# A change to a kernel

A Trainium2 kernel in raw Bass. Each change is traced through the code before it is run; then its result is given, and at the end why.

## The inputs

From the reference program:

~~~python
D_MODEL = 1024
BATCH = 1
SEQ = 256
DEPTH = 2
DEC_BATCH = 8
DEC_SEQ = 4
PAST_LEN = 256
PAGE_SIZE = 128
N_HEADS = 8
HEAD_DIM = D_MODEL // N_HEADS
IDX_HEADS = 8
IDX_DIM = 64
IDX_TOPK = 256
IDX_QBLOCK = 64
ATTN_SCALE = HEAD_DIM ** -0.5
ATTN_SPLITS = (N_HEADS * HEAD_DIM,
               2 * N_HEADS * HEAD_DIM,
               3 * N_HEADS * HEAD_DIM,
               3 * N_HEADS * HEAD_DIM + IDX_HEADS * IDX_DIM,
               3 * N_HEADS * HEAD_DIM + IDX_HEADS * IDX_DIM + IDX_DIM)
ATTN_IN = 3 * N_HEADS * HEAD_DIM + IDX_HEADS * IDX_DIM + IDX_DIM + IDX_HEADS
GM_CHUNK = 128
GM_WIDTH = D_MODEL
GM_GROUPS = 8
GM_GROUP_DIM = GM_WIDTH // GM_GROUPS
D_FF = 2816
N_EXPERTS = 8
TOP_K_EXPERTS = 2
D_FF_EXPERT = 3584
N_ATTN_LAYERS = (DEPTH + 1) // 2
N_GMLP_LAYERS = DEPTH // 2
EPS = 1e-6
NEG = -1e30
kernel_name = 'dsa_gmlp_hybrid_step'
~~~

The reference program's inputs, by name, type and shape:

~~~text
x_prompt: float32 [1, 256, 1024]
x_sample: float32 [8, 4, 1024]
cache_k: float32 [1, 20, 128, 8, 128]
cache_v: float32 [1, 20, 128, 8, 128]
cache_kidx: float32 [1, 20, 128, 64]
page_table: int32 [8, 2]
norm_mix: float32 [2, 1024]
norm_ffn: float32 [2, 1024]
attn_w_in: float32 [1, 1024, 3656]
attn_g_q: float32 [1, 128]
attn_g_k: float32 [1, 128]
attn_g_kidx: float32 [1, 64]
attn_w_out: float32 [1, 1024, 1024]
gm_w_in: float32 [1, 1024, 2048]
gm_ln_g: float32 [1, 1024]
gm_ln_b: float32 [1, 1024]
gm_w_s: float32 [1, 8, 128, 128]
gm_b_s: float32 [1, 8, 128]
gm_w_out: float32 [1, 1024, 1024]
ffn_w_gate: float32 [1, 1024, 2816]
ffn_w_up: float32 [1, 1024, 2816]
ffn_w_down: float32 [1, 2816, 1024]
moe_w_router: float32 [1, 1024, 8]
moe_w_gate: float32 [1, 8, 1024, 3584]
moe_w_up: float32 [1, 8, 1024, 3584]
moe_w_down: float32 [1, 8, 3584, 1024]
~~~

## The kernel

This version passes the check below. Parts that the changes do not touch are left out, as marked.

~~~python
import itertools
from contextlib import ExitStack
import concourse.bass as bass
from concourse import mybir
from concourse.alu_op_type import AluOpType as ALU
F32 = mybir.dt.float32
F32R = mybir.dt.float32r
I32 = mybir.dt.int32
ACT = mybir.ActivationFunctionType
AX = mybir.AxisListType
P = 128
D = 1024
# ... lines 13 to 15 left out
NS = NSEQ * TS
T = NP + NS
ROWS = [P, P, NS]
H, HD = 8, 128
# ... lines 20 to 26 left out
E = 8
CH = 512
NCH = DFE // CH
# ... lines 30 to 33 left out
MARK = -3e38
MARKED = -2e38
SCALE = HD ** -0.5
MAXBLK = (T + P - 1) // P
ITEMS = E * MAXBLK
FAR = 1000.0
V_AT = 11
QU = 4
WRING = 4
NV = 5
WD = 3
GATE, UP, DOWN = range(3)
# ... lines 46 to 56 left out
class Bank:
    def __init__(self, banks, full, freed):
        self.banks, self.full_sem, self.freed_sem = banks, full, freed
# ... lines 60 to 63 left out
    def ap(self, name):
        return self.banks[self.index[name] % len(self.banks)]
# ... lines 66 to 78 left out
def build(nc, a, out):
    ctx = ExitStack()
    def sem(name):
        return ctx.enter_context(nc.semaphore(name))
    def sb(name, shape, dt=F32, stack=None):
        return (stack or ctx).enter_context(nc.sbuf_tensor(name, shape, dt))
    def both(name, shape, stack=None):
        with ExitStack() as under:
            bits12 = sb(name + "_r", shape, F32R, stack=under)
        return sb(name, shape, stack=stack), bits12
# ... lines 89 to 105 left out
    iota = sb("iota", [P, P])
# ... lines 107 to 201 left out
    moe = ExitStack()
    wqh = sb("wqh", [P, NH, HALF], F32R, stack=moe)
    assert NH * HALF >= 2 * KD * T + 1024
    htok = sb("htok", [P, 5, D], F32R, stack=moe)
    sel = sb("sel", [P, 3, E], stack=moe)
    slot_of = sb("slot_of", [P, 3, ITEMS + 1], stack=moe)
    comb = sb("comb", [P, 3, ITEMS + 1], stack=moe)
    cnt_i = sb("cnt_i", [1, 1], I32, stack=moe)
    pick = sb("pick", [P, 3, P], F32R, stack=moe)
    pickT = sb("pickT", [P, 3 * P], F32R, stack=moe)
    xgh = sb("xgh", [P, KD, P], F32R, stack=moe)
    xgl = sb("xgl", [P, KD, P], F32R, stack=moe)
    ysb, ysbh = both("ysbh", [P, D], moe)
    xgr, ysbl = both("ysbl", [P, D], moe)
    heTh = sb("heTh", [P, CH], F32R, stack=moe)
    route = ExitStack()
    lg = sb("lg", [P, 3, 2 * E], stack=route)
    wk = sb("wk", [P, 3, 2 * E], stack=route)
    r8 = sb("r8", [P, 3, 8], stack=route)
    l8 = sb("l8", [P, 3, 8], stack=route)
    ex = sb("ex", [P, 3, E], stack=route)
    cden = sb("cden", [P, 3, 4], stack=route)
    pos = sb("pos", [P, 3, E], stack=route)
    cnt = sb("cnt", [P, 8], stack=route)
    route.close()
    heTl = sb("heTl", [P, CH], F32R, stack=moe)
    he = sb("he", [P, CH], stack=moe)
    xtok = sb("xtok", [P, 3, D], stack=moe)
    router_only = ExitStack()
    uT = sb("uT", [P, KD, T], stack=router_only)
    squares = sb("squares", [P, 3, CH], stack=router_only)
    wr = sb("wr", [P, KD, E], stack=router_only)
    wrg = sb("wrg", [P, KD, NS], stack=router_only)
# ... lines 235 to 250 stand in the diff
    a_full, a_act, a_dve = sem("a_full"), sem("a_act"), sem("a_dve")
    b_full, b_act, b_dve = sem("b_full"), sem("b_act"), sem("b_dve")
    A = Bank(banks[0:6], a_full, {"act": a_act, "dve": a_dve})
    B = Bank(banks[6:8], b_full, {"act": b_act, "dve": b_dve})
    w_in = [sem(f"w_in{i}") for i in range(RING)]
    x_in = [sem(f"x_in{i}") for i in range(3)]
    par_in, pt_in, kip_in, gm_in, wr_in, ws_in = (sem(n) for n in
        ("par_in", "pt_in", "kip_in", "gm_in", "wr_in", "ws_in"))
    const, zeros, chain, achain, pchain = (sem(n) for n in ("const", "zeros", "chain", "achain", "pchain"))
    sq_act, sq_dve, root, h_ready = (sem(n) for n in ("sq_act", "sq_dve", "root", "h_ready"))
    par_ok, kisq_ok, kiroot, kiT_ok, kip2_ok, kieps_ok = (sem(n) for n in ("par_ok", "kisq_ok", "kiroot", "kiT_ok", "kip2_ok", "kieps_ok"))
    hg_ready = sem("hg_ready")
    score_ok, masked, smask_ok, selw_ok = (sem(n) for n in ("score_ok", "masked", "smask_ok", "selw_ok"))
    qsq, qroot, qk_ok = (sem(n) for n in ("qsq", "qroot", "qk_ok"))
    neg_ok, exp_ok, p_ok = (sem(n) for n in ("neg_ok", "exp_ok", "p_ok"))
    kt_free, part_used = sem("kt_free"), sem("part_used")
    v_head, v_tail, v_used, o_used = (sem(n) for n in ("v_head", "v_tail", "v_used", "o_used"))
    pair_ok, stat_zero, stat_head = (sem(n) for n in ("pair_ok", "stat_zero", "stat_head"))
    qz_ok = sem("qz_ok")
    stored, kv_stored = sem("stored"), sem("kv_stored")
    ln_ok, lnroot, ws_ok, wsS_ok = (sem(n) for n in ("ln_ok", "lnroot", "ws_ok", "wsS_ok"))
    mk_ok, mix_ok, ln_bad = (sem(n) for n in ("mk_ok", "mix_ok", "ln_bad"))
    moe_zero, neg_m1, ex_ok, sel_ok, items_ok = (sem(n) for n in ("moe_zero", "neg_m1", "ex_ok", "sel_ok", "items_ok"))
    d_head, d_tail, p_tail, d_used = (sem(n) for n in ("d_head", "d_tail", "p_tail", "d_used"))
    h_head, h_tail, hh_head, hh_tail = (sem(n) for n in ("h_head", "h_tail", "hh_head", "hh_tail"))
    q_head, q_tail, q_used = sem("q_head"), sem("q_tail"), sem("q_used")
    usq_ok, usum_ok, r_ok, rk_ok, silu_ok, prod_ok, gelu_ok = (sem(n) for n in
        ("usq_ok", "usum_ok", "r_ok", "rk_ok", "silu_ok", "prod_ok", "gelu_ok"))
    late_ok = sem("late_ok")
    y_half = sem("y_half")
    hs_ok = sem("hs_ok")
    ss_zero, ss_ok, ssum_ok, rroot, uT_ok, wrg_ok = (sem(n) for n in
# ... lines 283 to 292 stand in the diff
    SCORES = {3 + g: g for g in range(6)}
    NU = 6
    unit_tile = [0, 0, 1, 1, 1, 1]
    unit_heads = [range(0, 4), range(4, 8), range(0, 2), range(2, 4), range(4, 6), range(6, 8)]
# ... lines 297 to 324 left out
    for half in range(2):
# ... lines 326 to 328 left out
        for half in range(2):
# ... lines 330 to 365 left out
    for half in range(2):
# ... lines 367 to 386 left out
        for half in range(2):
# ... lines 388 to 409 left out
        last = min(4 * i + 3, NFB - 1)
        stream += [(("fg", i), A.full(("fg", last))), (("fu", i), A.full(("fu", last)))]
    for half in range(2):
        for part in range(3):
# ... lines 414 to 428 left out
    for half in range(2):
# ... lines 430 to 433 left out
    for half in range(2):
        for part in range(3):
            quarters += [(("fd", half, part), "rows", q) for q in range(min(8, NFB - 8 * part) // 2)]
    for half in range(2):
# ... lines 438 to 460 left out
    def of_pair(g, pg, e, part, bank=None):
# ... lines 462 to 478 left out
        return htok[NS * low:NS * low + NS, 4, :]
    def half_of(g, h, ring=ring):
        return ring[expert_slot(g)][:, HALF * h:HALF * h + HALF]
    def place(kind, c, h=1):
# ... lines 483 to 490 stand in the diff
    BASE = {q_used: U0, q_tail: U0, y_out: 2}
    def start_counters(engine, *sems):
        for s in sems:
            engine.sem_inc(s, BASE[s])
# ... lines 495 to 513 left out
    def _(sp):
# ... lines 515 to 518 left out
        for n, (name, _) in enumerate(stream):
# ... lines 520 to 523 left out
            if n == 3:
                sp.wait_ge(pt_in, 16)
                for j in range(NSEQ * PAGES):
                    pg = sp.value_load(pt_i[0:1, j:j + 1], min_val=0, max_val=n_pool - 1)
                    sp.dma_start(kip[:, j, 0, :], a["cache_kidx"][0][bass.ds(pg, 1), :, :].rearrange("o s d -> (o s) d"))\
# ... lines 529 to 600 left out
    def _(pool):
        done = [0]
        def link(ins):
            done[0] += 1
            ins.then_inc(pchain, 1)
            pool.wait_ge(pchain, done[0])
# ... lines 607 to 610 left out
        def select(t, op, fill, base, pattern, cm):
            return nc.gpsimd.affine_select(out=t, in_=t, compare_op=op, fill=fill, base=base, pattern=pattern,
                                           channel_multiplier=cm)
# ... lines 614 to 630 left out
        select(vmask3[:], ALU.is_ge, 0.0, TS - 1, [[0, TS], [TS, NSEQ]], -1).then_inc(const, 1)
        pool.wait_ge(kip_in, 16 * NSEQ * PAGES)
        nc.gpsimd.tensor_copy(kip[:, :, 1, :], kip[:, :, 0, :]).then_inc(kip2_ok, 1)
        def tail_of(n):
            pool.wait_ge(d_head, n + 1)
            nc.gpsimd.tensor_tensor(in_tile(n, ring_r), in_tile(n), its_heads(n).bitcast(F32), ALU.subtract)\
# ... lines 637 to 640 left out
        select(sc0[:], ALU.is_ge, NEG, 0, [[-1, P]], 1)
        select(sc1[:], ALU.is_ge, NEG, P, [[-1, NP]], 1).then_inc(masked, 1)
# ... lines 643 to 651 left out
        select(sc0[:], ALU.is_ge, NEG, 0, [[-1, P]], 1)
        select(sc1[:], ALU.is_ge, NEG, P, [[-1, NP]], 1).then_inc(masked, 1)
# ... lines 654 to 656 left out
        for part in range(2):
# ... lines 658 to 660 left out
        pool.sem_inc(pair_ok, 1)
# ... lines 662 to 664 left out
        pool.wait_ge(*A.freed(("wst", 1)))
        select(wsT[:], ALU.is_ge, 0.0, 0, [[0, 8], [1, P]], -1).then_inc(ws_ok, 1)
        memsets((upper[:], 1.0))
        select(upper[:], ALU.is_ge, 0.0, -1, [[1, P]], -1)
        nc.gpsimd.iota(iota[:], [[1, P]], base=0, channel_multiplier=0, allow_small_or_imprecise_dtypes=True)
# ... lines 670 to 683 stand in the diff
            for blk in range(1, MAXBLK):
                last = nc.gpsimd.tensor_scalar(slot_of[0:r, m, E * blk:E * blk + E], pos[0:r, m, :], -FAR - P * blk, None, ALU.add)
        link(last)
        nc.gpsimd.tensor_copy(slot_of[NS:2 * NS, 2, E:ITEMS], slot_of[0:NS, 2, E:ITEMS]).then_inc(late_ok, 1)
        pool.wait_ge(hoh_ok, 6)
        for m in range(3):
            pool.dma_start(x_rows[P * m + P:P * m + P + ROWS[m], :], token_rows(m, 0).bitcast(F32)).then_inc(x_set, 16)
        pool.dma_start(x_rows[0:P, :], token_rows(0, 0).bitcast(F32)).then_inc(xg_in, 16)
        pool.wait_ge(*A.freed(("ho", 2, 1)))
        pool.wait_ge(x_set, 16 * 3)
        for m in range(3):
            pool.dma_start(x_rows[P * m + P:P * m + P + ROWS[m], :], token_rows(m, 1).bitcast(F32), accum_op=ALU.add)\
                .then_inc(x_set, 16)
        pool.wait_ge(*A.freed(("xo", 2, 1)))
# ... lines 698 to 720 stand in the diff
        for m in range(3):
            pool.dma_start(xtok[0:ROWS[m], m, :], z_rows[P * m + P:P * m + P + ROWS[m], :]).then_inc(xtok_in, 16)
    @block.scalar
    def _(act):
        nonlocal N_STORED
        done = [0]
        def link(ins):
            done[0] += 1
            ins.then_inc(achain, 1)
            act.wait_ge(achain, done[0])
        def copy(dst, src):
            return nc.scalar.activation(dst, src, ACT.Copy)
        def store(dst, src):
            nonlocal N_STORED
            N_STORED += 1
            act.dma_start(dst, src).then_inc(stored, 16)
        split = [0]
        def heads_before(stop):
            while split[0] < stop:
                n = split[0]
                act.wait_ge(*arrived_at[quarters[n][0]])
                ahead, first = (WRING, 0) if n < F0 else (WD, F0)
                if n >= first + ahead:
                    act.wait_ge(d_used, n - ahead + 1)
# ... lines 745 to 750 left out
        start_counters(act, y_out)
        act.dma_start(xin[:, 0, :], x_prompt[0:P, :]).then_inc(x_in[0], 16)
        for r, w in enumerate((a["norm_mix"][0], a["norm_ffn"][0], a["norm_mix"][1], a["norm_ffn"][1])):
# ... lines 754 to 758 left out
        def raw_heads(n, name, chunks, dst):
# ... lines 760 to 795 left out
        nc.scalar.activation(rt[:], B.ap("kissq")[:, 0:T], ACT.Sqrt, scale=1.0 / P).then_inc(b_act, 1)
        def take_indexer(n):
# ... lines 798 to 806 left out
            elif n in SCORES:
# ... lines 808 to 810 left out
                nc.scalar.activation(rl[:, g, :], A.ap(("is", g))[:], ACT.Relu, scale=ID ** -0.5).then_inc(a_act, 1)
# ... lines 812 to 814 left out
        for n in range(17):
# ... lines 816 to 821 left out
            if n >= 1:
# ... lines 823 to 826 left out
                nc.scalar.activation(rt2[:, j % 2, :], B.ap(("qkn", j))[:, 0:T], ACT.Sqrt, bias=epst[:, 0:1],
                                     scale=1.0 / HD).then_inc(b_act, 1)
# ... lines 829 to 944 left out
        nc.scalar.activation(rk[0:NS, 2:3], sums[0:NS, T + 2 * E:T + 2 * E + 1], ACT.Sqrt, bias=epst[0:NS, 0:1],
                             scale=1.0 / D)
        nc.scalar.activation(rt[:], sums[:, 0:T], ACT.Sqrt, bias=epst[:, 0:1], scale=1.0 / D).then_inc(b_act, 1)
        for half in range(2):
            heads_before(GV0 + QU * half + QU + WD)
            for m in range(3):
# ... lines 951 to 953 left out
                nc.scalar.activation(gv[0:r, m, CH * half:CH * half + CH], A.ap(("gv", m, half))[0:r, :], ACT.Gelu,
                                     scale=rk[0:r, m:m + 1]).then_inc(a_act, 1)
# ... lines 956 to 978 left out
        for m in range(KD):
            heads_before(min(GO0 + m + 1 + WD, GO0 + KD))
            act.wait_ge(*A.freed(("go", m)))
            nc.scalar.activation(uT[:, m, :], xT[:, m, :], ACT.Copy, scale=gT[:, 24 + m:25 + m]).then_inc(uT_ok, 1)
# ... lines 983 to 991 left out
        nc.scalar.activation(rtok[:, 0:3], ss[:, 0, 0:3], ACT.Sqrt, bias=epst[:, 0:1], scale=1.0 / D).then_inc(rroot, 1)
# ... lines 993 to 996 left out
        for m in range(3):
            for half in range(2):
                act.wait_ge(*A.full(("ho", m, half)))
                r = ROWS[m]
                nc.scalar.activation(token_rows(m, 0)[:, CH * half:CH * half + CH], A.ap(("ho", m, half))[0:r, :], ACT.Copy,
                                     scale=rtok[0:r, m:m + 1]).then_inc(hoh_ok, 1)
        GA_BANK = [banks[7], banks[1]]
        def take_rows(n, bank, half):
            act.wait_ge(ro_full, n)
# ... lines 1006 to 1014 left out
        def silu(i, c):
            nc.scalar.activation(he[:], banks[c % NCH % 2][:], ACT.Silu).then_inc(sg_ok, 1)
        def take_heT(i, c, dst):
            act.wait_ge(t_full, i * NCH + (c + 1))
            copy(dst, banks[6][:]).then_inc(heTh_ok, 1)
# ... lines 1020 to 1022 left out
        act.wait_ge(moe_zero, 1)
        for half in range(2):
            take_rows(half + 1, banks[6 + half], half)
        for half in range(2):
            act.wait_ge(ga_full, half + 1)
            take_gathered(banks[6 + half], half)
# ... lines 1029 to 1038 left out
        last_item = act.value_load(cnt_i[0:1, 0:1], min_val=E - 1, max_val=ITEMS - 1)
        def act_body(i, tiles):
            halves = 2 * len(tiles)
            last = tiles is LAST
            for p in range(3, halves if last else halves + 3):
                head(i, HPRO + p)
                kind, c = BODY[p // 2 % PER_ITEM]
                if p < halves and tiles[p // 2][0] == DOWN and (p % 2 == 0 or tiles[p // 2] == LAST[-1] and last):
# ... lines 1047 to 1049 left out
                    if c < NCH - 1 or not last:
                        act.wait_ge(*after_half(i, place(GATE, c + 1)))
                        silu(i, c + 1)
                if p == TURN_PICK + 2 and last:
                    act.wait_ge(pg_full, 1)
                    copy(pickT[:, 0:T], banks[7][:, 0:T]).then_inc(pickT_ok, 1)
                if p in TAKE and not last:
                    half = TAKE[p]
                    act.wait_ge(*after_half(i, place(UP, NCH - 1, half)))
                    act.wait_ge(ga_full, i * 2 + (half + 3))
# ... lines 1060 to 1066 stand in the diff
                if last and half == 0:
                    act.wait_ge(y_half, 1)
                elif last:
                    act.wait_ge(*after_half(i, halves - 1))
# ... lines 1071 to 1077 stand in the diff
        act_body(last_item, LAST)
        for k in range(6):
            m, part = k % 3, slice(CH * (k // 3), CH * (k // 3) + CH)
            act.wait_ge(sc_ok, k + 1)
            store(rows_of(o_y, m)[:, part], xtok[0:ROWS[m], m, part])
        act.wait_ge(stored, 16 * N_STORED)
    @block.vector
    def _(dve):
        v = nc.vector
        done = [0]
        def link(ins):
            done[0] += 1
            ins.then_inc(chain, 1)
            dve.wait_ge(chain, done[0])
        split, turned = [F0], [KD]
        def tails_before(stop):
            while split[0] < stop:
                n = split[0]
                dve.wait_ge(d_head, n + 1)
                v.tensor_tensor(in_tile(n, ring_r), in_tile(n), its_heads(n).bitcast(F32), ALU.subtract)\
                 .then_inc(d_tail, 1)
                split[0] += 1
        def h_tail_of(c):
            turned[0] += 1
            dve.wait_ge(h_head, turned[0])
            v.tensor_tensor(hL_r[:, c, :], hL[:, c, :], hT_r[:, c, :].bitcast(F32), ALU.subtract).then_inc(h_tail, 1)
        def raw_tail(n, m, heads):
            turned[0] += 1
            dve.wait_ge(h_head, turned[0])
            v.scalar_tensor_tensor(out=hL_r[:, m, :], in0=xT[:, m, :], scalar=gT[:, 8 * n + m:8 * n + m + 1],
                                   in1=heads[:, m, :].bitcast(F32), op0=ALU.mult, op1=ALU.subtract).then_inc(h_tail, 1)
# ... lines 1109 to 1118 left out
        for c in range(KD):
# ... lines 1120 to 1122 left out
            v.tensor_scalar(hE[:, c, :], A.ap(("xt", c))[:, 0:T], gT[:, c:c + 1], None, ALU.mult).then_inc(hg_ready, 1)
# ... lines 1124 to 1148 left out
        for c in range(KD):
            v.tensor_tensor(hN[:, c, :], hE[:, c, :], rt[:], ALU.mult).then_inc(h_ready, 1)
# ... lines 1151 to 1155 left out
        v.tensor_scalar(wiT[:], A.ap("wi")[0:IH, 64:64 + NS], IH ** -0.5, None, ALU.mult).then_inc(a_dve, 1)
        dve.wait_ge(*A.full("ki"))
        for c in range(KD):
            dve.wait_ge(h_head, c + 1)
            v.tensor_tensor(hE_r[:, c, :], hN[:, c, :], hT_r[:, c, :].bitcast(F32), ALU.subtract).then_inc(h_tail, 1)
        dve.wait_ge(*B.freed("kissq"))
        link(v.reciprocal(rt[:], rt[:]))
        v.scalar_tensor_tensor(out=kiT[:], in0=A.ap("ki")[:, 0:T], scalar=gT[:, 34:35], in1=rt[:],
                               op0=ALU.mult, op1=ALU.mult).then_inc(a_dve, 1)
# ... lines 1165 to 1167 left out
        v.tensor_tensor(selw[:, 1, :], selm[:, 1, :], A.ap("wrep")[:, 0:NS], ALU.mult).then_inc(a_dve, 1)
# ... lines 1169 to 1195 left out
        def rounds():
# ... lines 1197 to 1209 left out
            v.tensor_scalar(sc0[:], sc0[:], MARKED, NEG, ALU.is_gt, ALU.mult).then_inc(smask_ok, 1)
            v.tensor_scalar(sc1[:], sc1[:], MARKED, NEG, ALU.is_gt, ALU.mult).then_inc(smask_ok, 1)
# ... lines 1212 to 1221 left out
        for n in range(16):
            dve.wait_ge(*B.freed(("qkn", n)))
            link(v.reciprocal(rt2[:, n % 2, :], rt2[:, n % 2, :]))
            dst, g = (qT, 32) if n < 8 else (kT, 33)
            v.scalar_tensor_tensor(out=dst[:, n % 8, :], in0=A.ap(("qk", n))[:, 0:T], scalar=gT[:, g:g + 1],
                                   in1=rt2[:, n % 2, :], op0=ALU.mult, op1=ALU.mult).then_inc(a_dve, 1)
# ... lines 1228 to 1236 left out
        for name, dst in (("v", tok), ("kt", ktok)):
            for m in range(3):
                r = ROWS[m]
                dve.wait_ge(*A.full((name, m, 1)))
                v.tensor_copy(dst[0:r, m, CH:D], A.ap((name, m, 1))[0:r, :]).then_inc(a_dve, 1)
# ... lines 1242 to 1253 left out
        def softmax_out(u, rows, nh, w, half):
            dve.wait_ge(exp_ok, u + 1)
            link(v.reciprocal(st[0:rows, 2 * (u % 2) + 1, 4:4 + nh], st[0:rows, 2 * (u % 2) + 1, 0:nh]))
            v.tensor_tensor(half, half, st[0:rows, 2 * (u % 2) + 1, 4:4 + nh].unsqueeze(2).broadcast_to([rows, nh, w]),
                            ALU.mult).then_inc(p_ok, 1)
# ... lines 1259 to 1330 left out
        for f in range(NFB):
# ... lines 1332 to 1334 left out
            v.tensor_tensor(sg[:, f % 2, :], A.ap(("fg", f))[:, 0:T], rt[:], ALU.mult).then_inc(a_dve, 1)
# ... lines 1336 to 1339 left out
            v.tensor_tensor(hhl[:, f, :], A.ap(("fu", f))[:, 0:T], rt[:], ALU.mult).then_inc(a_dve, 1)
            dve.wait_ge(*A.freed(("fu", f)))
            dve.wait_ge(silu_ok, f + 1)
            v.tensor_tensor(hhl[:, f, :], hhl[:, f, :], sg[:, f % 2, :], ALU.mult).then_inc(prod_ok, 1)
# ... lines 1344 to 1346 left out
        for half in range(2):
# ... lines 1348 to 1362 left out
        v.tensor_tensor(wrg[:, :, 0:E], wr[:], gT[:, 24:32].unsqueeze(2).broadcast_to([P, KD, E]), ALU.mult).then_inc(wrg_ok, 1)
# ... lines 1364 to 1387 left out
        for c in range(KD):
            dve.wait_ge(*A.full(("gu", c)))
            v.tensor_tensor(gu[:, c, :], A.ap(("gu", c))[:, 0:T], rt[:], ALU.mult).then_inc(a_dve, 1)
# ... lines 1391 to 1405 left out
        for g in range(8):
# ... lines 1407 to 1416 left out
            v.tensor_tensor(hL[:, g, :], hL[:, g, :], gu[:, g, :], ALU.mult).then_inc(mix_ok, 1)
# ... lines 1418 to 1430 left out
        dve.wait_ge(moe_zero, 1)
        dve.wait_ge(*B.full("rt"))
        for m in range(3):
            r = ROWS[m]
            last = v.tensor_scalar(lg[0:r, m, 0:E], B.ap("rt")[0:r, E * m:E * m + E], rtok[0:r, m:m + 1], None, ALU.mult)
        last.then_inc(b_dve, 1)
        dve.wait_ge(*B.freed("rt"))
        for m in range(3):
            last = v.max(r8[0:ROWS[m], m, :], lg[0:ROWS[m], m, 0:E])
        link(last)
        for m in range(3):
            last = v.tensor_copy(l8[0:ROWS[m], m, 0:2], r8[0:ROWS[m], m, 0:2])
        link(last)
        for m in range(3):
            r = ROWS[m]
            last = v.match_replace(wk[0:r, m, :], l8[0:r, m, :], lg[0:r, m, :], MARK)
        link(last)
        for m in range(3):
            last = v.tensor_scalar(sel[0:ROWS[m], m, :], wk[0:ROWS[m], m, 0:E], MARKED, None, ALU.is_lt)
        last.then_inc(sel_ok, 1)
        dve.wait_ge(sel_ok, 1)
        def minus(dst, src, head):
            return v.tensor_tensor(dst, src, head.bitcast(F32), ALU.subtract)
        for m in range(3):
            for half in range(2):
                r, part = ROWS[m], slice(CH * half, CH * half + CH)
                dve.wait_ge(hoh_ok, 2 * m + half + 1)
                v.scalar_tensor_tensor(out=token_rows(m, 1)[:, part], in0=A.ap(("ho", m, half))[0:r, :],
                                       scalar=rtok[0:r, m:m + 1], in1=token_rows(m, 0)[:, part].bitcast(F32),
                                       op0=ALU.mult, op1=ALU.subtract).then_inc(a_dve, 1)
        def combine():
            dve.wait_ge(ex_ok, 3)
            v.reciprocal(cden[:, 0:2, 2:3], cden[:, 0:2, 1:2])
            link(v.reciprocal(cden[0:NS, 2, 2:3], cden[0:NS, 2, 1:2]))
            for m in range(3):
                r = ROWS[m]
# ... lines 1467 to 1473 stand in the diff
        v.tensor_copy(pos[0:NS, 2, :], A.ap("pos")[0:NS, 2 * E:3 * E]).then_inc(a_dve, 1)
        dve.wait_ge(*A.freed("pos"))
        for m in range(3):
            r = ROWS[m]
            last = v.scalar_tensor_tensor(out=pos[0:r, m, :], in0=pos[0:r, m, :], scalar=FAR, in1=sel[0:r, m, :],
                                          op0=ALU.add, op1=ALU.mult)
        link(last)
        for m in range(3):
            last = v.tensor_scalar(slot_of[0:ROWS[m], m, 0:E], pos[0:ROWS[m], m, :], -FAR, None, ALU.add)
        link(last)
        link(v.tensor_copy(slot_of[NS:2 * NS, 2, 0:E], slot_of[0:NS, 2, 0:E]))
        def picks(item):
            for m in range(3):
                r = P
                last = v.tensor_scalar(pick[0:r, m, :], iota[0:r, :], slot_of[0:r, m, bass.ds(item, 1)], None,
                                       ALU.is_equal)
            return last
        picks(0).then_inc(pick_ok, 1)
        for m in range(3):
            r = ROWS[m]
            v.tensor_scalar(cden[0:r, m, 0:1], r8[0:r, m, 0:1], -1.0, None, ALU.mult)
            last = v.tensor_scalar(ex[0:r, m, :], sel[0:r, m, :], 1.0, -NEG, ALU.subtract, ALU.mult)
        link(last)
        for m in range(3):
            r = ROWS[m]
            v.tensor_tensor(ex[0:r, m, :], ex[0:r, m, :], lg[0:r, m, 0:E], ALU.add).then_inc(neg_m1, 1)
        link(v.tensor_reduce(r8[0:1, 0, 0:1], cnt[0:1, 0:E], AX.X, ALU.max))
        link(v.tensor_scalar(r8[0:1, 0, 1:2], r8[0:1, 0, 0:1], float(P), float(E), ALU.is_gt, ALU.mult))
        link(v.tensor_scalar(r8[0:1, 0, 2:3], r8[0:1, 0, 0:1], float(2 * P), float(E), ALU.is_gt, ALU.mult))
        link(v.tensor_tensor(r8[0:1, 0, 3:4], r8[0:1, 0, 1:2], r8[0:1, 0, 2:3], ALU.add))
# ... lines 1504 to 1513 stand in the diff
            x = xtok[0:ROWS[m], m, CH * half:CH * half + CH]
            v.scalar_tensor_tensor(out=x, in0=bank[0:ROWS[m], :], scalar=comb[0:ROWS[m], m, bass.ds(i, 1)],
                                   in1=x, op0=ALU.mult, op1=ALU.add).then_inc(sc_ok, 1)
        def tail(i, n):
            dve.wait_ge(q_head, i * HI + (n + 1))
            minus(lo_buf(n), half_of(n // 2, n % 2), hi_buf(n)).then_inc(q_tail, 1)
        def gathered_tails(bank, half, n):
            dve.wait_ge(xgh_ok, n)
            part = slice(4 * half, 4 * half + 4)
            minus(xgl[:, part, :], bank[:].rearrange("p (k s) -> p k s", k=4), xgh[:, part, :]).then_inc(xg_ok, 1)
        def hidden(i, c):
            dve.wait_ge(sg_ok, i * NCH + (c + 1))
            v.tensor_tensor(he[:], he[:], banks[2 + c % NCH % 2][:], ALU.mult).then_inc(he_ok, 1)
        def heT_tails(i, c, low, high):
            dve.wait_ge(heTh_ok, i * NCH + (c + 1))
            minus(low, banks[6][:], high).then_inc(heT_ok, 1)
        tail(0, 0)
        for half in range(2):
            gathered_tails(banks[6 + half], half, half + 1)
# ... lines 1533 to 1539 left out
        def dve_body(i, tiles):
            halves = 2 * len(tiles)
            last = tiles is LAST
            for p in range(3, halves if last else halves + 3):
                ends = last and p == halves - 2
                if ends:
                    dve.wait_ge(*after_half(i, place(UP, NCH - 1)))
                    hidden(i, NCH - 1)
                tail(i, HPRO + p)
                if p < halves and tiles[p // 2][0] == DOWN:
                    c = tiles[p // 2][1]
                    if p % 2 == (1 if last and c == NCH - 1 else 0):
                        heT_tails(i, c, *((heTl2, heTh2) if last and c == NCH - 1 else (heTl[:], heTh[:])))
# ... lines 1553 to 1571 stand in the diff
                part = slice(CH * half, CH * half + CH)
# ... lines 1573 to 1584 stand in the diff
        dve_body(last_item, LAST)
        dve.wait_ge(xtok_in, 16 * 3)
        for k in range(6):
            add_back(last_item + 1, k, banks[END_BANK[k]])
    @block.tensor
    def _(pe):
        mm = nc.tensor.matmul
        tr = nc.tensor.transpose
        def weights(name):
            pe.wait_ge(*arrived_at[name])
        def sum_of_squares(n):
# ... lines 1596 to 1599 left out
            if n == 2:
                for m in range(3):
                    r = ROWS[m]
                    last = mm(bank[0:r, T + E * m:T + E * m + E], rt[:, P * m:P * m + r], ones[:, 0:E],
# ... lines 1604 to 1640 left out
        def project_tokens_split(name, half, n0, tails, seen=None):
# ... lines 1642 to 1768 left out
        for half in range(2):
# ... lines 1770 to 1907 left out
        for half in range(2):
# ... lines 1909 to 1928 left out
        for half in range(2):
# ... lines 1930 to 1991 left out
        for m in range(3):
            r = ROWS[m]
            last = mm(B.ap("rt")[0:r, E * m:E * m + E], lgT[:, P * m:P * m + r], sum4[:, 0:E], start=True, stop=True)
# ... lines 1995 to 2000 left out
        for m in range(4):
            r = ROWS[m] if m < 3 else P
            parts = list(range(min(m, 2) + 1)) if m < 3 else [0, 1, 2]
            for k in parts:
                kr = ROWS[k]
                left = upper[0:kr, 0:r] if k == m else ones[0:kr, 0:r]
                last = mm(A.ap("pos")[0:r, E * m:E * m + E], left, sel[0:kr, k, :], start=(k == 0), stop=(k == parts[-1]))
        last.then_inc(a_full, 1)
        def gather_rows(half, bank):
            part = slice(CH * half, CH * half + CH)
            for m in range(2):
                for low in range(2):
                    mm(bank[:], pick[:, m, :], token_rows(m, low)[:, part], start=(m == 0 and low == 0), stop=False)
            last = mm(bank[:], pick[:, 2, :], htok[:, 4, part], start=False, stop=True)
            last.then_inc(ro_full, 1)
# ... lines 2016 to 2018 left out
                last = tr(bank[:, P * j:P * j + P], xgr[:, P * c:P * c + P], ident[:])
            last.then_inc(ga_full, 1)
        def scatter(k, bank):
            m, half = k % 3, k // 3
# ... lines 2023 to 2032 stand in the diff
            w_h, w_l = hi_buf(n), lo_buf(n)
            if kind != DOWN:
                bank = banks[2 * kind + c % NCH % 2][:]
                for j in range(4):
                    k, part = 4 * h + j, slice(CH * j, CH * j + CH)
# ... lines 2038 to 2040 left out
            else:
# ... lines 2042 to 2045 left out
                for j, k in steps:
                    left = slice(P * (2 * h + j), P * (2 * h + j) + P)
                    first, final = c == 0 and h == 0 and j == 0, c == NCH - 1 and h == 1 and j == 1
                    part = slice(1024 * j + CH * k, 1024 * j + CH * k + CH)
                    bank = banks[4 + k][:]
                    mm(bank, x_h[:, left], w_h[:, part], start=first, stop=False)
# ... lines 2052 to 2056 left out
        def turn(i, c):
            pe.wait_ge(he_ok, i * NCH + (c + 1))
            for j in range(4):
                last = tr(banks[6][:, P * j:P * j + P], he[:, P * j:P * j + P], ident[:])
            last.then_inc(t_full, 1)
        A.room(pe, "spare")
        pe.wait_ge(moe_zero, 1)
        spare(A.ap("spare"), pickT[:, 0:P], ysbh[:, 0:CH], 10)
        pe.wait_ge(*A.freed(("ho", 2, 1)))
        pe.wait_ge(pick_ok, 1)
        pe.wait_ge(*B.freed("rt"))
        for half in range(2):
            gather_rows(half, banks[6 + half])
        for half in range(2):
            pe.wait_ge(xgr_ok, half + 1)
            turn_rows(half, banks[6 + half])
        spare(A.ap("spare"), pickT[:, 0:P], ysbh[:, 0:CH], 5)
# ... lines 2074 to 2078 left out
        last_item = pe.value_load(cnt_i[0:1, 0:1], min_val=E - 1, max_val=ITEMS - 1)
        def pe_body(i, tiles):
            last = tiles is LAST
            for p in range(2 * len(tiles)):
                kind, c = tiles[p // 2]
                if p % 2 and kind == DOWN and c == NCH - 2 and last:
                    turn(i, NCH - 1)
                if p % 2 == 0:
# ... lines 2087 to 2092 left out
                    elif kind == UP:
                        turn(i, c - 1)
                    if kind == DOWN:
                        pe.wait_ge(heT_ok, i * NCH + (c + 1))
                        if c == 0:
                            pe.wait_ge(y_out, i * 2 + 2)
# ... lines 2099 to 2112 stand in the diff
                    piece.then_inc(pg_full, 1)
                if p in TURN_ROWS and not last:
                    half = TURN_ROWS[p]
                    if half == 0:
                        pe.wait_ge(xg_in, i * 16 + 32)
                    else:
                        pe.wait_ge(sg_ok, i * NCH + 6)
                    turn_rows(half, (banks[7], banks[1])[half])
# ... lines 2121 to 2124 left out
        for k in range(6):
            pe.wait_ge(y_ok, k // 3 + 1)
            scatter(k, banks[END_BANK[k]])
# ... lines 2128 to 2139 left out
def kernel(**inputs):
# ... lines 2141 to 2146 left out
    for name in INS:
        x = np.ascontiguousarray(inputs[name])
        arrays[f"in_{name}"] = x
        ins[name] = nc.dram_tensor(f"in_{name}", x.shape, mybir.dt.from_np(x.dtype), kind="ExternalInput").ap()
# ... lines 2151 to 2156 left out
~~~

## The check

Each version is built for the chip and then run in the instruction-level simulator with its race detector on. The run must end, and the outputs must be finite and agree with the reference within bounds. A version can fail by a data race, a semaphore race, a deadlock, NaN or inf, wrong values, a read of memory that it has not written, or a refusal by the build. The simulator fills memory that was never written with NaN and refuses most reads of bytes that still belong to an earlier tile.

## Change 1, to the kernel above

~~~diff
--- before.py
+++ after.py
@@ -235,16 +235,19 @@
     lgT = sb("lgT", [P, T], stack=router_only)
     router_only.close()
     wql = sb("wql", [P, NH, HALF], F32R, stack=moe)
-    comb2 = sb("comb2", [P, ITEMS, 3, 2], F32R, stack=moe)
-    wcol = sb("wcol", [P, 3, 4], F32R, stack=moe)
-    ids = sb("ids", [P, 4], stack=moe)
-    dump = sb("dump", [P, 1], stack=moe)
-    w_slot = sb("w_slot", [P, 2], stack=moe)
-    idx_from = sb("idx_from", [P, 1], I32, stack=moe)
-    idx_to = sb("idx_to", [P, 1], I32, stack=moe)
+    empty = sb("empty", [P, ITEMS, 2], I32, stack=moe)
+    entry = sb("entry", [P, 3, 2, 2], I32, stack=moe)
+    flat = sb("flat", [P, 3, E], stack=moe)
+    ahead = sb("ahead", [P, 3, E], stack=moe)
+    mine = sb("mine", [P, 3, 2, 2, E], stack=moe)
+    first = sb("first", [P, 3, E], stack=moe)
+    row_at = sb("row_at", [P, 3, 2], I32, stack=moe)
+    slots_from = sb("slots_from", [P, 2], I32, stack=moe)
+    slots_to = sb("slots_to", [P, 2], I32, stack=moe)
     ss = sb("ss", [P, 2, 4], stack=moe)
     rtok = sb("rtok", [P, 4], stack=moe)
     moe.close()
+    slot_rows = nc.dram_tensor("slot_rows", [ITEMS * P, 2], I32).ap()
     x_rows = nc.dram_tensor("x_rows", [T + P, D], F32).ap()
     z_rows = nc.dram_tensor("z_rows", [T + P, D], F32).ap()
     banks = [ctx.enter_context(nc.psum_tensor(f"bank{i}", [P, 512], F32)) for i in range(8)]
@@ -283,10 +286,10 @@
         ("ss_zero", "ss_ok", "ssum_ok", "rroot", "uT_ok", "wrg_ok"))
     t_full, pg_full, ga_full, sc_full = (sem(n) for n in ("t_full", "pg_full", "ga_full", "sc_full"))
     ro_full, xgr_ok = sem("ro_full"), sem("xgr_ok")
-    wcol_zero, wcol_ok, ix_full, to_ok, from_ok, w_ok, y_out = (sem(n) for n in
-        ("wcol_zero", "wcol_ok", "ix_full", "to_ok", "from_ok", "w_ok", "y_out"))
+    comb_ok, table_set, table_in, from_in, to_in, y_out = (sem(n) for n in
+        ("comb_ok", "table_set", "table_in", "from_in", "to_in", "y_out"))
     x_set, z_set, xg_in, z_in, xtok_in = (sem(n) for n in ("x_set", "z_set", "xg_in", "z_in", "xtok_in"))
-    gathers, scatters = sem("gathers"), sem("scatters")
+    gathers, scatters, looks = sem("gathers"), sem("scatters"), sem("looks")
     heTh_ok, xgh_ok, hoh_ok, yh_ok = (sem(n) for n in ("heTh_ok", "xgh_ok", "hoh_ok", "yh_ok"))
     sg_ok, he_ok, heT_ok, xg_ok, pickT_ok, y_ok, pick_ok, sc_ok = (sem(n) for n in
         ("sg_ok", "he_ok", "heT_ok", "xg_ok", "pickT_ok", "y_ok", "pick_ok", "sc_ok"))
@@ -483,8 +486,7 @@
         return 2 * BODY.index((kind, c)) + h
     def after_half(i, p):
         return q_used, i * HI + (U0 + HPRO + p + 1)
-    SLOTS_OF = place(DOWN, 0)
-    NEXT_OF = place(DOWN, 1)
+    LAST_PICK = place(DOWN, 0)
     TURN_PICK = place(DOWN, 2)
     TURN_ROWS = {place(DOWN, 4): 0, place(GATE, 6): 1}
     TAKE = {place(DOWN, 5): 0, place(GATE, NCH, 0): 1}
@@ -670,14 +672,22 @@
         nc.gpsimd.memset(ss[:], 0.0).then_inc(ss_zero, 1)
         pool.wait_ge(stored, 16 * 4)
         pool.wait_ge(*A.freed(("go", KD - 1)))
-        nc.gpsimd.iota(ids[:, 0:3], [[P, 3]], base=P, channel_multiplier=1, allow_small_or_imprecise_dtypes=True)
-        nc.gpsimd.iota(dump[:], [[1, 1]], base=0, channel_multiplier=1, allow_small_or_imprecise_dtypes=True)
-        nc.gpsimd.memset(wcol[:].bitcast(F32), 0.0)
-        for t, v in ((slot_of, -FAR), (comb, 0.0), (lg, MARK), (l8, MARK), (pickT, 0.0), (ysbh, 0.0)):
+        nc.gpsimd.memset(empty[:].bitcast(F32), 0.0)
+        nc.gpsimd.iota(first[:], [[0, 3], [P, E]], base=0, channel_multiplier=0, allow_small_or_imprecise_dtypes=True)
+        for t, v in ((slot_of, -FAR), (comb, 0.0), (sel, 0.0), (lg, MARK), (l8, MARK), (pickT, 0.0), (ysbh, 0.0)):
             last = nc.gpsimd.memset(t[:] if t.dtype == F32 else t[:].bitcast(F32), v)
         link(last)
         last = nc.gpsimd.memset(htok[2 * NS:P, 4, :].bitcast(F32), 0.0)
         last.then_inc(moe_zero, 1)
+        pool.wait_ge(moe_zero, 1)
+        nc.gpsimd.iota(empty[:, :, 0], [[0, ITEMS]], base=0, channel_multiplier=1)
+        for choice in range(2):
+            last = nc.gpsimd.iota(entry[:, :, choice, 0], [[P, 3]], base=P, channel_multiplier=1)
+        link(last)
+        for q in range(4):
+            part = slice(q * ITEMS // 4, (q + 1) * ITEMS // 4)
+            pool.dma_start(slot_rows.rearrange("(i p) c -> p i c", p=P)[:, part, :], empty[:, part, :])\
+                .then_inc(table_set, 16)
         pool.wait_ge(items_ok, 1)
         for m in range(3):
             r = ROWS[m]
@@ -698,23 +708,68 @@
         for m in range(3):
             pool.dma_start(z_rows[P * m + P:P * m + P + ROWS[m], :], xtok[0:ROWS[m], m, :]).then_inc(z_set, 16)
         pool.dma_start(z_rows[0:P, :], xtok[:, 0, :]).then_inc(z_in, 16)
+        pool.wait_ge(late_ok, 1)
+        def two(dst, a_, b_, op):
+            link(nc.gpsimd.tensor_tensor(dst, a_, b_, op))
+        slot0, weight, chosen = slot_of[:, :, 0:E], comb[:, :, 1:1 + E], sel[:].bitcast(F32)
+        link(nc.gpsimd.tensor_scalar(flat[:], slot0, float(P), float((E - 1) * P), ALU.is_ge, ALU.mult))
+        two(first[:], first[:], flat[:], ALU.add)
+        link(nc.gpsimd.tensor_scalar(flat[:], slot0, float(2 * P), float((E - 1) * P), ALU.is_ge, ALU.mult))
+        two(first[:], first[:], flat[:], ALU.add)
+        two(first[:], first[:], slot0, ALU.add)
+        so_far = [chosen, flat[:], ahead[:]]
+        for turn, n in enumerate((1, 2)):
+            nc.gpsimd.tensor_copy(so_far[turn + 1][:, :, 0:n], so_far[turn][:, :, 0:n])
+            two(so_far[turn + 1][:, :, n:E], so_far[turn][:, :, n:E], so_far[turn][:, :, 0:E - n], ALU.add)
+        nc.gpsimd.tensor_copy(flat[:, :, 0:4], ahead[:, :, 0:4])
+        two(flat[:, :, 4:E], ahead[:, :, 4:E], ahead[:, :, 0:4], ALU.add)
+        link(nc.gpsimd.tensor_scalar(ahead[:], flat[:], 1.5, 1.0, ALU.is_lt, ALU.mult))
+        two(mine[:, :, 0, 0, :], ahead[:], chosen, ALU.mult)
+        two(mine[:, :, 1, 0, :], chosen, mine[:, :, 0, 0, :], ALU.subtract)
+        pool.wait_ge(comb_ok, 1)
+        for choice in range(2):
+            two(mine[:, :, choice, 1, :], mine[:, :, choice, 0, :], weight, ALU.mult)
+            two(mine[:, :, choice, 0, :], mine[:, :, choice, 0, :], first[:], ALU.mult)
+        parts = mine[:].rearrange("p m c k e -> p (m c k) e")
+        for n in (4, 2, 1):
+            two(parts[:, :, 0:n], parts[:, :, 0:n], parts[:, :, n:2 * n], ALU.add)
+        nc.gpsimd.tensor_copy(row_at[:], mine[:, :, :, 0, 0])
+        link(nc.gpsimd.tensor_copy(entry[:, :, :, 1].bitcast(F32), mine[:, :, :, 1, 0]))
+        pool.wait_ge(table_set, 16 * 4)
+        for m in range(3):
+            for choice in range(2):
+                pool.sem_inc(looks, 1)
+                pool.indirect_dma_start(
+                    out=slot_rows, in_=entry[0:ROWS[m], m, choice, :], in_offset=None,
+                    out_offset=bass.IndirectOffsetOnAxis(ap=row_at[0:ROWS[m], m, choice:choice + 1], axis=0))\
+                    .then_inc(table_in, 16)
         pool.wait_ge(x_set, 16 * 6)
         pool.wait_ge(xg_in, 16)
         pool.wait_ge(z_set, 16 * 3)
         pool.wait_ge(z_in, 16)
+        pool.wait_ge(table_in, 16 * 6)
         pool.wait_ge(items_ok, 1)
         last_item = pool.value_load(cnt_i[0:1, 0:1], min_val=E - 1, max_val=ITEMS - 1)
+        slots_of_item = slot_rows.rearrange("(i p) c -> i p c", p=P)
+        def look_up(dst, item, landed):
+            pool.sem_inc(looks, 1)
+            pool.dma_start(dst[:], slots_of_item[bass.ds(item, 1), :, :].rearrange("o p c -> (o p) c"))\
+                .then_inc(landed, 16)
         with pool.Fori(0, last_item) as i:
-            pool.wait_ge(from_ok, i + 1)
+            pool.wait_ge(xg_in, i * 16 + 16)
+            look_up(slots_from, i + 1, from_in)
+            pool.wait_ge(from_in, i * 16 + 16)
             pool.wait_ge(ga_full, i * 2 + 2)
             pool.sem_inc(gathers, 1)
             pool.indirect_dma_start(out=xgr[:], out_offset=None, in_=x_rows,
-                                    in_offset=bass.IndirectOffsetOnAxis(ap=idx_from[:, 0:1], axis=0)).then_inc(xg_in, 16)
-            pool.wait_ge(to_ok, i + 1)
+                                    in_offset=bass.IndirectOffsetOnAxis(ap=slots_from[:, 0:1], axis=0)).then_inc(xg_in, 16)
+            pool.wait_ge(z_in, i * 16 + 16)
+            pool.wait_ge(y_out, i * 2 + 2)
+            look_up(slots_to, i, to_in)
+            pool.wait_ge(to_in, i * 16 + 16)
             pool.wait_ge(y_out, i * 2 + 4)
-            pool.wait_ge(z_in, i * 16 + 16)
             pool.sem_inc(scatters, 1)
-            pool.indirect_dma_start(out=z_rows, out_offset=bass.IndirectOffsetOnAxis(ap=idx_to[:, 0:1], axis=0),
+            pool.indirect_dma_start(out=z_rows, out_offset=bass.IndirectOffsetOnAxis(ap=slots_to[:, 0:1], axis=0),
                                     in_=ysb[:], in_offset=None, compute_op=ALU.add).then_inc(z_in, 16)
         pool.wait_ge(z_in, last_item * 16 + 16)
         pool.sem_inc(scatters, 1)
@@ -1060,7 +1115,7 @@
                     take_gathered(GA_BANK[half], half)
             if not last:
                 act.wait_ge(*after_half(i, halves - 1))
-                act.wait_ge(w_ok, i + 1)
+                act.wait_ge(to_in, i * 16 + 16)
             act.wait_ge(z_in, i * 16 + 16)
             for half in range(2):
                 part = slice(CH * half, CH * half + CH)
@@ -1071,7 +1126,8 @@
                 if last:
                     copy(ysbh[:, part], banks[4 + half][:]).then_inc(yh_ok, 1)
                 else:
-                    nc.scalar.activation(ysb[:, part], banks[4 + half][:], ACT.Copy, scale=w_slot[:, 0:1])\
+                    nc.scalar.activation(ysb[:, part], banks[4 + half][:], ACT.Copy,
+                                         scale=slots_to[:, 1:2].bitcast(F32))\
                         .then_inc(y_out, 1)
         with act.Fori(0, last_item) as i:
             act_body(i, BODY)
@@ -1467,7 +1523,7 @@
                 last = v.tensor_scalar(comb[0:r, m, 1:1 + ITEMS].rearrange("p (b e) -> p b e", e=E),
                                        ex[0:r, m, :].unsqueeze(1).broadcast_to([r, MAXBLK, E]),
                                        cden[0:r, m, 2:3], None, ALU.mult)
-            link(last)
+            last.then_inc(comb_ok, 1)
         dve.wait_ge(*A.full("pos"))
         v.tensor_copy(cnt[:, 0:E], A.ap("pos")[:, 3 * E:4 * E])
         v.tensor_copy(pos[:, 0:2, :], A.ap("pos")[:, 0:2 * E].rearrange("p (m e) -> p m e", m=2))
@@ -1504,10 +1560,6 @@
         v.tensor_scalar(cnt_i[0:1, 0:1], r8[0:1, 0, 3:4], float(E - 1), None, ALU.add).then_inc(items_ok, 1)
         dve.wait_ge(items_ok, 1)
         last_item = dve.value_load(cnt_i[0:1, 0:1], min_val=E - 1, max_val=ITEMS - 1)
-        def weights_of(item):
-            return v.tensor_copy(wcol[:, :, 1:3], comb2[:, bass.ds(item, 1), :, :].rearrange("p i m c -> p (i m) c"))
-        def row_numbers(dst, c):
-            return v.tensor_tensor(dst[:, 0:1], banks[7][:, c:c + 1], dump[:, 0:1], ALU.max)
         def add_back(i, k, bank):
             m, half = k % 3, k // 3
             dve.wait_ge(sc_full, k + 1)
@@ -1553,19 +1605,9 @@
                 if p % 6 == 0 and p >= 6 and not ends:
                     dve.wait_ge(*after_half(i, place(UP, p // 6)))
                     hidden(i, p // 6)
-                if p == SLOTS_OF + 2 and not last:
-                    dve.wait_ge(ix_full, i * 2 + 1)
-                    dve.wait_ge(z_in, i * 16 + 16)
-                    row_numbers(idx_to, 0).then_inc(to_ok, 1)
-                    dve.wait_ge(y_out, i * 2 + 2)
-                    v.tensor_scalar(w_slot[:, 0:1], banks[7][:, 1:2], banks[7][:, 2:3], None, ALU.add)\
-                        .then_inc(w_ok, 1)
-                    picks(i + 1).then_inc(pick_ok, 1)
-                if p == NEXT_OF + 2 and not last:
-                    dve.wait_ge(ix_full, i * 2 + 2)
-                    dve.wait_ge(xg_in, i * 16 + 16)
-                    row_numbers(idx_from, 4).then_inc(from_ok, 1)
-                    weights_of(i + 1).then_inc(wcol_ok, 1)
+                if p == LAST_PICK and last:
+                    dve.wait_ge(ro_full, 2)
+                    picks(i).then_inc(pick_ok, 1)
                 if p in TAKE and not last:
                     gathered_tails(GA_BANK[TAKE[p]], TAKE[p], i * 2 + (TAKE[p] + 3))
             for half in range(2 if last else 0):
@@ -1573,12 +1615,6 @@
                 dve.wait_ge(yh_ok, half + 1)
                 minus(ysbl[:, part], banks[4 + half][:], ysbh[:, part]).then_inc(y_ok, 1)
         GA_BANK = [banks[7], banks[1]]
-        v.tensor_copy(wcol[:, 0:2, 0:1].rearrange("p m c -> p (m c)"), ids[:, 0:2])
-        v.tensor_copy(wcol[0:NS, 2, 0:1], ids[0:NS, 2:3])
-        weights = comb[:, :, 1:ITEMS + 1].rearrange("p m i -> p i m")
-        link(v.tensor_copy(comb2[:, :, :, 0], weights))
-        link(v.tensor_tensor(comb2[:, :, :, 1], weights, comb2[:, :, :, 0].bitcast(F32), ALU.subtract))
-        weights_of(0).then_inc(wcol_ok, 1)
         dve.wait_ge(late_ok, 1)
         with dve.Fori(0, last_item) as i:
             dve_body(i, BODY)
@@ -2023,10 +2059,6 @@
             part, left = slice(CH * half, CH * half + CH), pickT[:, P * m:P * m + P]
             mm(bank[:], left, ysbh[:, part], start=True, stop=False)
             mm(bank[:], left, ysbl[:, part], start=False, stop=True).then_inc(sc_full, 1)
-        def numbers(c):
-            for m in range(3):
-                last = mm(banks[7][:, c:c + 4], pick[:, m, :], wcol[:, m, :], start=(m == 0), stop=(m == 2))
-            last.then_inc(ix_full, 1)
         def half_tile(i, n, kind, c, last_item=False):
             h = n % 2
             pe.wait_ge(q_tail, i * HI + (U0 + n + 1))
@@ -2099,14 +2131,8 @@
                 elif kind == GATE and c == NCH:
                     pe.wait_ge(xg_ok, i * 2 + 4)
                 half_tile(i, HPRO + p, kind, c, last)
-                if p == SLOTS_OF and not last:
-                    pe.wait_ge(wcol_ok, i + 1)
-                    pe.wait_ge(pick_ok, i + 1)
-                    numbers(0)
-                if p == NEXT_OF and not last:
-                    pe.wait_ge(pick_ok, i + 2)
-                    numbers(4)
                 if p == TURN_PICK and last:
+                    pe.wait_ge(pick_ok, 2)
                     for m in range(3):
                         r = ROWS[m]
                         piece = tr(banks[7][:, P * m:P * m + r], pick[0:r, m, :].bitcast(F32), ident[0:r, 0:r])
~~~

### Trace

1. The hunks in order.
 - SBUF: comb2, wcol, ids, dump, w_slot, idx_from and idx_to go. empty, entry, flat, ahead, mine, first, row_at, slots_from and slots_to come. DRAM slot_rows is added.
 - Semaphores: comb_ok, table_set, table_in, from_in, to_in and looks replace the ix/to/from/w/wcol ones.
 - SLOTS_OF becomes LAST_PICK; NEXT_OF goes.
 - Pool setup: empty, first, sel and entry are filled, then four DMAs go to slot_rows.
 - Pool: slot rows and weights are computed, with six indirect writes before the loop and two lookups in each loop trip.
 - ACT: waits to_in; scale is slots_to[:, 1:2].
 - DVE: combine ends with comb_ok; picks(i) runs only in the last item; the comb2 set-up goes.
 - PE: numbers() goes; pick_ok 2 is awaited at TURN_PICK.

2. Sizes. T = 256 + 32 = 288, so MAXBLK = 3 and ITEMS = 24. Old bytes per partition: 576+48+16+4+8+4+4 = 660. New: 192+48+96+96+384+96+24+8+8 = 952. Growth is 292 bytes. slot_rows has 3072 rows of 2. The semaphores number 7 before and 7 after.

3. Is slot_rows written in full before it is read? `empty[:]` is memset to zero, then column 0 gets iota with channel_multiplier 1, so entry (p, item) = (p, 0). The `link(last)` on the entry iota follows both on the Pool queue, and each core works on its own partitions in order. Slices q*6..(q+1)*6 cover 24 items. Every row starts as (dump row p, weight 0), with p in 0..127, the padding rows that x_rows and z_rows also receive. The scatters wait `table_set, 16 * 4`, the full count. Closed.

4. The row formula. A selected token has slot0 = pos, an unselected one -1000. Item E*blk+e holds slot0 - 128*blk, so the row is 128*(8*blk+e) + slot0 - 128*blk = 128*e + slot0 + 896*blk. `first` starts at 128*e, gains 896 if slot0 >= 128 and 896 again if >= 256, then slot0. For e=7, slot0=287: 896+1792+287 = 2975 = 23*128+31. Correct and inside 3072; float32 is exact here.

5. The prefix sum. Turn 0 (n=1): flat = chosen plus the left neighbour. Turn 1 (n=2): ahead = sums over four. The last pair gives flat = the inclusive sum over eight. With experts 2 and 5 chosen, flat = 0,0,1,1,1,2,2,2; ahead (<1.5) = 1,1,1,1,1,0,0,0; mine choice 0 = expert 2 and choice 1 = expert 5. Sources and destinations differ until the in-place fold, which reads and writes identical elements 0:n and reads n:2n. The copies without a link precede a linked op and are the same cores' earlier work. Closed.

6. Unwritten rows. For m=2, only 32 partitions of sel and comb come from DVE. `(sel, 0.0)` joins slot_of and comb in the memset list, and slot_of[32:64, 2, 0:E] is a copy. All inputs are finite and unchosen ones are multiplied by 0. DVE writes sel only after `dve.wait_ge(moe_zero, 1)`. Pool reads sel and slot_of after items_ok, which DVE raises later than both. Only rows 0:ROWS[m] of entry are scattered. No NaN arises.

7. comb. Does removing `link(last)` lose an order? Pool waits comb_ok before weight is read. DVE's own reader, add_back, runs after `xtok_in, 16 * 3`, which Pool issues after that wait. Is Pool stuck on comb_ok? combine waits ex_ok 3; its call is in lines left out, but the removed comb2 lines used its result before the loop, so it sits ahead of it and needs nothing from the new Pool code. Closed.

8. The six scatters. Are they races against each other? Two tokens of one expert have different slots; the two choices of a token are different experts. All 576 destination rows are distinct, so no byte is written twice, and the skill's "DMA: Bandwidth & Descriptors" demand for unique indices within a scatter is met. The only wait is the total, 16*6 = 96, before any lookup. How the detector sizes an indirect write cannot be read from the lines; the bytes do not meet. The casts to int32 of row_at and the bit copy into entry column 1 are linked before the DMAs.

9. Pool loop, trip 0. xg_in 16 is met; look_up(slots_from, 1); from_in 16; ga_full 2; gather raises xg_in to 32. z_in 16 and y_out 2 (BASE 2) are met; look_up(slots_to, 0); to_in 16. ACT waits to_in 16, writes ysb, y_out becomes 4; the scatter brings z_in to 32.
 Trip 5: xg_in 96 means gather 4 finished reading slots_from. z_in 96 means scatter 4 finished with slots_to, and y_out 12 means ACT finished item 4's scale. to_in can reach 96 only from this lookup. Last trip, last_item-1, looks up last_item for the gather. Each semaphore has one DMA in flight.

10. Is there a cycle? PE needs xg_in i*16+32 for turning rows; Pool issues that gather after ga_full 2i+2, given by the former item (initially 2). ACT needs to_in, whose lookup needs only item i-1. None of these depends on the current item's end. Closed.

11. Operands. slots_to[:, 1:2].bitcast(F32) is a [P,1] SBUF scale, legal for ScalarE and 4-byte aligned. Pool touches only SBUF. The int32 iotas write int32 tiles. entry[..., 1].bitcast(F32) keeps the width.

12. DVE picks(i), last item. The pick readers are gather_rows, closed by ro_full 2, and the transposes. pick_ok runs 1 then 2; PE waits 2 at TURN_PICK = place(DOWN, 2), DVE issues at place(DOWN, 0), after tail HPRO+p. DVE needs no PE half beyond that point first. i is last_item, within slot_of's 25 columns, the column picks(i+1) once used.

13. Bank 7. With numbers() gone, the turned rows and final transposes remain in the item bodies. In the last item the same wait from item last_item-1 frees the bank for transposes. ysbl over xgr and ysbh over ysb are closed by ga_full/xgh_ok and z_in.

14. Names and places. `ahead, first` in heads_before and `first, final` in half_tile are local to those functions. Whether a left-out line rebinds them, or what lived beneath the moved ss and the new tiles before, is not printed.

15. Weighing. No fault follows from the lines. The riskiest new access is the reuse of slots_to while ACT or a scatter reads it, closed by `y_out, i * 2 + 2` and `z_in, i * 16 + 16`; next are the six unordered scatters, disjoint by the row formula. The forecast is a pass, with some doubt left on how those scatters are judged.

Verdict before the run: it passes the check (chance of passing: 73 in 100).

### Result

The version failed with a data race.

~~~text
RaceCondition: Single-core race (core 0)
WRITE(heTl) without proper synchronization with prior op READ(cden) which is DVE instruction #634, but this WRITE is only synchronized with DVE instructions through #631.
Prior Instruction I-4348 : DVE TensorScalarPtr out=[dt.float32@comb_set+51:[[75, 32], [1, 24]]] in=[dt.float32@ex_set+16:[[24, 32], [0, 3], [1, 8]], dt.float32@cden_set+10:[[12, 32], [1, 1]]] op0=AluOpType.mult reverse0=False op1=AluOpType.bypass reverse1=False apply_transpose=False is_tensor_scalar_addr=False is_scalar_tensor_tensor=False is_tensor_tensor_scan=False negate_second_output=False  update:S[comb_ok]++1
Current Instruction I-4370 : DVE TensorTensor wait:S[heTh_ok]>=R[DVE_tmp_4367] out=[dt.float32r@heTl_set:[[512, 128], [1, 512]]] in=[dt.float32@bank6_set:[[512, 128], [1, 512]], dt.float32@heTh_set:[[512, 128], [1, 512]]] op=AluOpType.subtract  update:S[heT_ok]++1
~~~

## Trying a fix

The prior operation, #634, is the m = 2 multiply in `combine()`: 32 partitions, `cden` offset 2*4 + 2 = 10, `comb` offset 2*25 + 1 = 51. Counting back over three multiplies, #631 is the linked reciprocal, the last operation that DVE awaited. `route.close()` puts `heTl` over `cden`, so `heT_tails` overwrites what #634 reads. Its wait on `heTh_ok` does not cover #634. The change replaced `link(last)` by `last.then_inc(comb_ok, 1)`, which informs Pool only, and removed the later comb2 links. Step 7 looked only at readers of `comb`. DVE can itself wait for that increment; waiting inside `combine()` covers all three multiplies and the other route tiles, and keeps Pool's signal. The other printed unlinked writes end in a link or an awaited semaphore.

~~~diff
--- before.py
+++ after.py
@@ -1525,4 +1525,5 @@
                                        cden[0:r, m, 2:3], None, ALU.mult)
             last.then_inc(comb_ok, 1)
+            dve.wait_ge(comb_ok, 1)
         dve.wait_ge(*A.full("pos"))
         v.tensor_copy(cnt[:, 0:E], A.ap("pos")[:, 3 * E:4 * E])
~~~

The wait takes the place that `link(last)` had, so DVE passes #634 before any write to `heTl`. `comb_ok` is raised once, to 1, and both DVE and Pool wait for 1, so no count shifts; the increment needs nothing later, so no deadlock follows. No space is added. The remaining risk is a second fault hidden behind this one, chiefly the six unordered indirect writes to `slot_rows` and the lookups after them. Chance of passing: 80 in 100.

The patched version passed the check.

The pass confirms that the reported race is gone and that no second fault hid behind it in this check; the patched version was not run on a chip. The patch cures the fault with a real wait and keeps every line of the change. It gives up only DVE running on while #634 finishes, an overlap that the kernel before the change lacked too. DVE's own wait is not the only way: a wait later, ahead of the first `heT_tails`, or a wait there on a signal that Pool raises after its wait for `comb_ok`, would give the same order. The call of `combine()` is in lines left out: the message shows #634 ahead of the write to `heTl`, and that the call is made once is inferred.

## Why change 1 failed

The race detector's rule, as the message applies it, is that issue order on VectorE does not order a write after an earlier read there; a wait or an explicit drain must. Before the change, DVE's own wait on `chain` gave that order.

On a chip (not run) harm is unlikely. The Trainium skill's TensorE page calls VectorE's queue strict FIFO, and other DVE operations such as `tail` stand between the read and the write. The skill's measured same-engine hazard is a read after a write, whereas this is a write after a read.

The trace in hindsight. Step 7 went wrong. It asked of the removed `link(last)` only who reads `comb` and whether Pool could be stuck, and wrote "Closed". It assumed that the wait protected the result alone and never asked which later write needed the inputs' reads finished.

Step 13 checked the reuse of `xgr` by `ysbl` and of `ysb` by `ysbh`, but not `heTl` over the `route` buffers. The printed allocation shows that reuse: `cden = sb("cden", [P, 3, 4], stack=route)`, then `route.close()`, then `heTl = sb("heTl", [P, CH], F32R, stack=moe)`. The diff also shows that every `link` of the comb2 block goes and that `late_ok` is the wait left there before the loop.

Step 15's "No fault follows from the lines" is therefore false. Step 5's "Sources and destinations differ until the in-place fold" overlooks the in-place multiply of `mine[:, :, choice, 0, :]` by `first[:]` ahead of the fold; it reads and writes the same elements, so nothing turned on it. The recounts of bytes, slot rows, prefix sums and trip 5 in steps 2, 4, 5, 8 and 9 hold.

To carry over. When a same-engine completion wait is removed, or replaced by an increment that another engine awaits, check that a wait, direct or through another engine's signal, or an explicit drain still stands before the first engine overwrites what those operations read or touches what they wrote, including buffers allocated over the bytes of a closed stack.
